# A change to a kernel

A Trainium2 kernel in raw Bass. Each change is traced through the code before it is run; then its result is given, and at the end why.

## The inputs

From the reference program:

~~~python
D_MODEL = 1024
BATCH = 1
SEQ = 512
DEPTH = 4
DEC_BATCH = 1
DEC_SEQ = 32
PAST_LEN = 256
CHUNK = 64
EPS = 1e-6
NEG_INF = -1e30
MIXER_PATTERN = ('gla', 'band_attn', 'rglru')
GLA_HEADS = 4
GLA_DK = D_MODEL // 2 // GLA_HEADS
GLA_DV = D_MODEL // GLA_HEADS
GLA_GATE_RANK = 16
GLA_GATE_TAU = 16.0
GLA_IN = 2 * GLA_HEADS * GLA_DK + 2 * GLA_HEADS * GLA_DV
ATT_HEADS = 16
ATT_DH = D_MODEL // ATT_HEADS
ATT_PREV_CHUNKS = 8
ATT_BAND = ATT_PREV_CHUNKS * CHUNK
ATT_MAX_REL = 128
LRU_WIDTH = ((4 * D_MODEL // 3 + 255) // 256) * 256
LRU_BLOCKS = 16
LRU_BLOCK = LRU_WIDTH // LRU_BLOCKS
CONV_WIDTH = 4
LRU_C = 8.0
D_FF = ((8 * D_MODEL // 3 + 255) // 256) * 256
kernel_name = 'hybrid_streaming_encoder_step'
~~~

The reference program's inputs, by name, type and shape:

~~~text
x_prompt: float32 [1, 512, 1024]
x_sample: float32 [1, 32, 1024]
state_l0_gla: float32 [1, 4, 128, 256]
cache_l1_k: float32 [1, 256, 16, 64]
cache_l1_v: float32 [1, 256, 16, 64]
state_l2_h: float32 [1, 1536]
state_l2_conv: float32 [1, 3, 1536]
state_l3_gla: float32 [1, 4, 128, 256]
l0_norm_mix: float32 [1024]
l0_gla_w_in: float32 [1024, 3072]
l0_gla_w_gate_a: float32 [1024, 16]
l0_gla_w_gate_b: float32 [16, 512]
l0_gla_b_gate: float32 [512]
l0_gla_head_norm: float32 [256]
l0_gla_w_out: float32 [1024, 1024]
l0_norm_ffn: float32 [1024]
l0_ffn_w_in: float32 [1024, 5632]
l0_ffn_w_out: float32 [2816, 1024]
l1_norm_mix: float32 [1024]
l1_att_w_qkv: float32 [1024, 3072]
l1_att_rel_bias: float32 [16, 257]
l1_att_w_out: float32 [1024, 1024]
l1_norm_ffn: float32 [1024]
l1_ffn_w_in: float32 [1024, 5632]
l1_ffn_w_out: float32 [2816, 1024]
l2_norm_mix: float32 [1024]
l2_lru_w_in: float32 [1024, 3072]
l2_lru_conv_w: float32 [4, 1536]
l2_lru_conv_b: float32 [1536]
l2_lru_w_rgate: float32 [16, 96, 96]
l2_lru_b_rgate: float32 [1536]
l2_lru_w_igate: float32 [16, 96, 96]
l2_lru_b_igate: float32 [1536]
l2_lru_lambda: float32 [1536]
l2_lru_w_out: float32 [1536, 1024]
l2_norm_ffn: float32 [1024]
l2_ffn_w_in: float32 [1024, 5632]
l2_ffn_w_out: float32 [2816, 1024]
l3_norm_mix: float32 [1024]
l3_gla_w_in: float32 [1024, 3072]
l3_gla_w_gate_a: float32 [1024, 16]
l3_gla_w_gate_b: float32 [16, 512]
l3_gla_b_gate: float32 [512]
l3_gla_head_norm: float32 [256]
l3_gla_w_out: float32 [1024, 1024]
l3_norm_ffn: float32 [1024]
l3_ffn_w_in: float32 [1024, 5632]
l3_ffn_w_out: float32 [2816, 1024]
final_norm: float32 [1024]
~~~

## The kernel

This version passes the check below. Parts that the changes do not touch are left out, as marked.

~~~python
from contextlib import ExitStack
import concourse.bass as bass
from concourse import mybir
F32 = mybir.dt.float32
F32R = mybir.dt.float32r
U32 = mybir.dt.uint32
ALU = mybir.AluOpType
ACT = mybir.ActivationFunctionType
AX = mybir.AxisListType
ds = bass.ds
P = 128
D_MODEL, SEQ, DEC_SEQ, PAST = 1024, 512, 32, 256
TOK = SEQ + DEC_SEQ
HALF = TOK // 2
XT = D_MODEL // P
EPS = 1e-6
NEG_INF = -1e30
GLA_HEADS, GLA_DK, GLA_DV, GATE_RANK, GATE_TAU = 4, 128, 256, 16, 16.0
GATE_ROWS = 6 * GATE_RANK
CHUNK = 64
NCHUNK = SEQ // P
QT = SEQ // P
VT = GLA_DV // P
ATT_HEADS, ATT_DH, MAX_REL = 16, 64, 128
PAIRS = ATT_HEADS // 2
REL = 2 * MAX_REL + 1
BT_ROW = SEQ + P
CT = PAST // P
# ... lines 29 to 35 stand in the diff
LRU_W, LRU_BLK, CONV_W, LRU_C = 1536, 96, 4, 8.0
LT = LRU_W // P
GT = 3
NGROUP = LT // GT
CPAD = CONV_W - 1
GATE_TILES = [[(0, 0), (1, 0)], [(0, 1), (1, 1), (2, 1)], [(1, 2), (2, 2)]]
GATE_LIST = [t for row in GATE_TILES for t in row]
GATE_SIDE = {(1, 0): (slice(0, 64), slice(0, 128)), (0, 1): (slice(96, 128), slice(0, 64)),
             (2, 1): (slice(0, 32), slice(64, 128)), (1, 2): (slice(64, 128), slice(0, 128))}
GATES_APART = [(0, (0,)), (1, (0,)), (0, (1,)), (1, (1,)), (0, (2,)), (1, (2,))]
GATES_PAIRED = [(0, (0, 2)), (1, (0, 2)), (0, (1,)), (1, (1,))]
def gate_parts(g):
    return GATES_PAIRED if g else GATES_APART
def gates_done(g):
    return len(GATES_APART) + (g - 1) * len(GATES_PAIRED) if g else 0
def gate_read(g, w, t):
    return 2 * GT * g + [(v, n) for v, tiles in gate_parts(g) for n in tiles].index((w, t)) + 1
CW = TOK + CPAD + 1
CH = CW // 2
CS = SEQ + CPAD
LRU_PERIOD = 2 * GT * XT
LRU_BLOCKS = 2 * LT
LRU_OUT = [(0, 0, LT - GT), (1, 0, LT), (0, LT - GT, LT)] + [(m, 0, LT) for m in range(2, XT)]
LRU_OUT_K = [k1 - k0 for _, k0, k1 in LRU_OUT]
# ... lines 60 to 69 left out
KMAX = 12
KQ = XT // 2
# ... lines 72 to 116 left out
def encoder_step(nc, d, o, layers=4):
# ... lines 118 to 130 left out
    with ctx:
        def sb(name, shape, dt=F32, c=ctx):
            return c.enter_context(nc.sbuf_tensor(name, shape, dt))
        def sem(name):
            return ctx.enter_context(nc.semaphore(name))
        x = sb("x", [P, XT, TOK])
        xg_hi = sb("xg_hi", [P, XT, TOK], F32R)
# ... lines 138 to 140 left out
        w_his, w_los = sb("w_hi", [P, 2 * KMAX + KQ, P], F32R), sb("w_lo", [P, 2 * KMAX + KQ, P], F32R)
        w_hi, w_lo = ([t[:, s * (KMAX + KQ):s * (KMAX + KQ) + KMAX, :] for s in range(2)] for t in (w_his, w_los))
# ... lines 143 to 154 left out
        rstd = sb("rstd", [P, TOK])
# ... lines 156 to 183 left out
        def make_gla(a):
            b = {n: a("gla_" + n, [P, TOK]) for n in
                 ("q", "k", "z", "mn", "ez", "b", "eb", "enb", "ekd", "ke", "kd", "inv", "sq0", "sq1")}
            b["yv"] = b["q"]
            b["wb_in"], b["low_in"] = b["sq0"][0:GATE_ROWS, 0:GLA_HEADS * GLA_DK], b["sq1"][0:GATE_ROWS, :]
            b["qe"] = [a(f"gla_qe{c}", [P, TOK]) for c in range(2)]
            b["dec"] = [a(f"gla_dec{c}", [P, NCHUNK + 1]) for c in range(2)]
            for n in ("v", "r", "o"):
                b[n] = a("gla_" + n, [P, VT, TOK])
            b.update(low=a("gla_low", [GATE_ROWS, TOK], F32R), wb=a("gla_wb", [GATE_ROWS, GLA_HEADS * GLA_DK], F32R),
# ... lines 194 to 228 left out
        ST, FF, GL, AT, LR, EN = (with_region(m) for m in
                                  (make_start, make_ffn, make_gla, make_att, make_lru, make_end))
        slot = [ctx.enter_context(nc.psum_tensor(f"slot{s}", [P, 2, 512], F32)) for s in range(2)]
        aux = [ctx.enter_context(nc.psum_tensor(f"aux{i}", [P, 2, 512], F32)) for i in range(2)]
        A0, A1, A2, A3 = (aux[i // 2][:, i % 2, :] for i in range(4))
        def halves(ap):
            return ap.rearrange("p (a n) -> p a n", a=2)
        def one(t, m, cols=slice(0, TOK), rows=slice(0, P)):
            return t[rows, ds(m, 1), cols].rearrange("p a n -> p (a n)")
        bias_dram = nc.dram_tensor("bias_scratch", (ATT_HEADS, BT_ROW), F32).ap()
        s_vec, s_rel, s_bs = sem("vec_rows_in"), sem("rel_in"), sem("bias_stored")
        s_xr, s_g0 = [sem(f"x_rows_in{t}") for t in range(QT + 1)], sem("first_gain_in")
        s_wlo1, s_whi1, s_x0a, s_rsq = sem("w_lo_first"), sem("w_hi_first"), sem("x_start_act"), sem("row_squares")
        s_vk, s_pk = sem("vector_consts"), sem("pool_consts")
        s_vt, s_vc = sem("vectors_turned"), sem("vectors_ready")
        s_raw = [sem(f"raw_in{s}") for s in range(2)]
        s_mid, s_bm = sem("gla_mid"), sem("gla_b_from_mid")
        s_hi, s_lo, s_mm, s_free = sem("w_hi"), sem("w_lo"), sem("block_done"), sem("block_read")
        s_xt, s_x0, s_xhi, s_xlo = sem("x_turned"), sem("x_start"), sem("xg_hi"), sem("xg_lo")
        s_xsq, s_xad, s_sq = sem("x_square"), sem("square_added"), sem("squares_summed")
        s_st1, s_rms, s_inv, s_st2, s_rstd = (sem(n) for n in ("mean_mm", "rms", "inv_rms", "inv_spread", "inv_ready"))
        s_sg, s_h, s_hhi, s_hlo = sem("ffn_silu"), sem("ffn_h"), sem("h_hi"), sem("h_lo")
        s_rawb, s_ws, s_wh, s_wl, s_pr = (sem("seven_" + n) for n in ("raw_b_in", "w_sums", "w_hi", "w_lo", "product"))
        s_out7, s_dcp, s_tact, s_tdve, s_xd = sem("seven_summed"), sem("seven_d_b_copied"), sem("t_act"), sem("t_dve"), sem("x_from_scaled")
        s_wb, s_gm, s_z, s_abs, s_exp, s_ln, s_mn, s_g, s_b, s_e, s_df, s_ekd = (sem("gla_" + n) for n in (
            "gate_b_in", "gate_mm", "z", "abs", "exp", "ln", "min", "g", "cumsum", "exps", "diff", "exp_kd"))
        s_qe, s_ke, s_kd, s_vtm, s_vte, s_kdm, s_kde, s_atm, s_ate, s_um, s_s, s_om, s_oe, s_sil = (sem("gla_" + n) for n in (
# ... lines 256 to 262 stand in the diff
        s_kc = [sem(f"att_cache_in{c}") for c in range(2)]
        s_btm, s_tm, s_te, s_kvo, s_sm, s_sc, s_p, s_iv, s_pn, s_ptm, s_pte, s_pvm, s_ahi, s_alo = (
            sem("att_" + n) for n in ("bias_masked", "turned", "turned_read", "kv_out", "score_mm",
                                      "score", "prob", "inv_sum", "prob_normed", "prob_turned", "prob_read",
                                      "pv_mm", "y_hi", "y_lo"))
        s_qkh, s_qkl = sem("att_qk_hi"), sem("att_qk_lo")
        s_last, s_lastx = sem("att_last_pair_mm"), sem("att_last_pair_added")
        s_pad, s_gw0, s_gin, s_gelu, s_cst, s_c0, s_tap, s_tail, s_gmm, s_gsg, s_th, s_ta, s_w, s_sqr, s_ix, s_u, s_scan, s_htail = (
            sem("lru_" + n) for n in ("pad", "gate_zero", "gate_in", "gelu", "conv_state", "conv0", "taps", "x_tail",
                                      "gate_mm", "sigmoid", "tanh", "exps", "w", "sqrt", "ix", "u", "scan", "h_tail"))
        s_lyv, s_lyhi, s_lylo, s_tlm, s_tlr, s_tlo, s_le, s_l = (sem("lru_" + n) for n in (
            "y", "y_hi", "y_lo", "tail_turned", "tail_rows", "tail_out", "lam_exp", "lam"))
        s_xf, s_ym, s_ye, s_yd, s_ya, s_yo = (sem(n) for n in (
            "end_x_gain", "end_turned", "end_rows", "end_scaled_dve", "end_scaled_act", "y_out"))
        s_eh, s_ea, s_esq, s_exf, s_esum, s_est, s_erms, s_einv, s_etn = (sem("end_part_" + n) for n in (
            "mm", "x", "square", "x_gain", "squares_summed", "mean_mm", "rms", "inv_rms", "turned"))
        s_hp = sem("head_square")
        def one3(t, n, a, b, parts=slice(0, P)):
            return t[parts, ds(n, 1), a:b].rearrange("p a n -> p (a n)")
        ORDER = ["mix_in", "mix_out", "up0", "down0", "up1", "down1"]
        END_BANKS = ((A3, A2), (A0, A1))
        END_PARTS = ((slice(2 * P, TOK), (2, 3, QT)), (slice(0, 2 * P), (0, 1)))
        END_LAST = (XT - 1) * P
        END_AT = {0: A0[:, 0:P], 2: A0[:, P:2 * P], QT: A0[:, 2 * P:3 * P], 1: A1[:, 0:P], 3: A1[:, P:2 * P]}
        SCORE_BANK = (A0, A1)
        QK_COLS = (("q", slice(DEC_SEQ, TOK)), ("k", slice(0, SEQ)))
        TURN_W = [P, 2 * P, 0, 0, (CT + 1) * DEC_SEQ]
        def turn_bank(t, e):
            return (A3, A2)[e] if t in (2, 3) else A3[:, e * TURN_W[t]:(e + 1) * TURN_W[t]]
        def item(t):
            return (ALL, (t + 1) * P) if t < QT else (SAMPLE, PAST + DEC_SEQ)
        def heads_at(n):
            return [(h, n - GLA_STEPS * h) for h in range(GLA_HEADS) if 0 <= n - GLA_STEPS * h < 3 * GLA_STEPS]
# ... lines 296 to 301 stand in the diff
        def gate_slots(g):
            return {0: (50, 52, 57, 60, 62, 65), NGROUP - 1: (50, 53, 55, 57)}.get(g, (50, 54, 57, 59))
        def gate_bank(g, part, t):
            return aux[part % 2 if t == 1 or not g else t // 2]
        OUTER_BANK = (A1, A2, A3, A1, A0)
        GLA_STEPS = 4 * XT
        GLA_BLOCKS = 6 * GLA_HEADS + 1
        R0 = 4 * GLA_HEADS + 1
        def w3(name):
            return d[name].rearrange("(k p) n -> p k n", p=P)
        def gain(name, m):
            return vec_a[:, ds(m + COL_A[name], 1)]
        def norm_after(i, what):
            if what == "mix_out":
                return f"l{i}_norm_ffn"
            return f"l{i + 1}_norm_mix" if i < last else "final_norm"
        def norm_no(i, name):
            if name == "mix_out":
                return stat_of[i, "ffn"]
            return stat_of[i + 1, "mix"] if i < last else stat_of["final"]
        def next_k(i, name):
# ... lines 323 to 329 left out
            return "low" if MIXERS[i + 1] == "gla" else XT
# ... lines 331 to 333 left out
        def up_banks(hf, u, p0):
            pair = aux if u % 2 == 0 and (hf or u) else slot
# ... lines 336 to 352 left out
        def raw4(at, n):
            r, _, rest = w_raw(at)
            return tiles4(r, rest + n * KQ)
        def raw_apart(at):
            r, _, rest = w_raw(at)
# ... lines 358 to 360 left out
        X_BANKS = [slot[m // 2][:, m % 2, :] for m in range(4)] + [A0, A1, A2, A3]
        X_BY_ACT = (3, 5, 6, 7)
        def low_part(par, n):
            at = w_hi[par][:, 0:XT, 0:GATE_ROWS].rearrange("p k (c n) -> p k c n", n=2 * GATE_RANK)
# ... lines 365 to 370 left out
        def _(sp):
# ... lines 372 to 408 left out
            for i in range(layers):
                pre, kind = f"l{i}_", MIXERS[i]
# ... lines 411 to 442 left out
                elif kind == "att":
# ... lines 444 to 473 left out
                    sp.wait_ge(s_mm, b0 + 1)
# ... lines 475 to 545 left out
        def _(act):
# ... lines 547 to 549 left out
            def split(b, par, kt):
# ... lines 551 to 553 left out
                if not (isinstance(b, int) and b < 2):
                    act.wait_ge(s_mm, b - 1)
                if kt == "low":
                    act.activation(low_part(par, 0), low_raw(par), ACT.Copy).then_inc(s_hi, 1)
                else:
                    act.activation(w_hi[par][:, 0:kt, :], raw[par][:, 0:kt, :], ACT.Copy).then_inc(s_hi, 1)
            def xg_split(m, norm):
                act.activation(one(xg_hi, m), one(x, m), ACT.Copy, scale=gain(norm, m)).then_inc(s_xhi, 1)
# ... lines 562 to 585 left out
            split(0, 0, "low")
            act.wait_ge(s_vc, 1)
            def first_weights(part):
                tiles = slice(part * XT // 2, (part + 1) * XT // 2)
                act.wait_ge(s_raw[1], 16)
                act.activation(w_hi[1][:, tiles, :], raw[1][:, tiles, :], ACT.Copy).then_inc((s_whi1, s_hi)[part], 1)
# ... lines 592 to 624 left out
            def gla(i, b0):
# ... lines 626 to 655 left out
                def v_rows(h, j):
# ... lines 657 to 660 left out
                    ins = act.activation(GL["v_t"][:, 0:QT, vj], (A0, A1)[j][:, :].rearrange("p (t n) -> p t n", n=P), ACT.Copy)
# ... lines 662 to 665 left out
                def o_read(h, j):
                    q, sq, bank = h + 4 * gl, GL[("sq0", "sq1")[j]], (A0, A1)[j]
                    act.wait_ge(s_om, 2 * q + j + 1)
                    act.wait_ge(s_on, 2 * q)
                    act.wait_ge(s_hst, q)
                    if j:
                        for n in range(VT):
                            cols = slice(n * DEC_SEQ, (n + 1) * DEC_SEQ)
                            act.activation(GL["o"][:, n, SEQ:TOK], A2[:, cols], ACT.Copy)
                            act.activation(GL[("sq0", "sq1")[n]][:, SEQ:TOK], A2[:, cols], ACT.Square)
                    act.activation(GL["o"][:, j, 0:SEQ], bank[:, :], ACT.Copy)
                    act.activation(sq[:, 0:SEQ], bank[:, :], ACT.Square).then_inc(s_oe, 1)
                def head_rms(h):
                    q = h + 4 * gl
                    act.wait_ge(s_hst, q + 1)
                    act.wait_ge(s_on, 2 * q)
                    act.activation(GL["inv"][:, 0:SEQ], A0[:, :], ACT.Sqrt, bias=eps[:, 0:1])
                    act.activation(GL["inv"][:, SEQ:TOK], A1[:, 0:DEC_SEQ], ACT.Sqrt, bias=eps[:, 0:1]).then_inc(s_hrt, 1)
                def silu(m):
                    act.wait_ge(s_free, b0 + R0 + m + 1)
                    act.activation(GL["r"][:, m % 2, :], GL["r"][:, m % 2, :], ACT.Silu).then_inc(s_sil, 1)
                def y_split(m):
# ... lines 688 to 694 stand in the diff
                    if n == 35:
                        kd_rows(h)
                    if n in (38, 40):
                        v_rows(h, (38, 40).index(n))
                    if n in (58, 62):
                        o_read(h, (58, 62).index(n))
                    if n == 67:
                        head_rms(h)
                if b0:
# ... lines 704 to 713 stand in the diff
                        split(b0 + b + 1, (b0 + b + 1) % 2, XT)
                    if k == 2 and b > R0:
                        silu(b - 1 - R0)
                    if k == 5 and b > R0:
                        y_split(b - 1 - R0)
                    for h, m in heads_at(n):
                        head_step(h, m)
                silu(XT - 1)
                y_split(XT - 1)
            def attention(i, b0):
                def probs(j, t):
                    z, (rows, w) = j * ITEMS + t, item(t)
                    for e in range(2):
                        r = 2 * (t % 2) + e
                        act.wait_ge(s_sc, 2 * z + e + 1)
                        if z >= 2:
                            act.wait_ge(s_ptm, z - 1)
                        act.activation(AT["p"][r][rows, 0:w], AT["sc"][e][rows, 0:w], ACT.Exp, bias=AT["nmax"][rows, r:r + 1],
                                       scale=-1.0, accum_out=AT["tot"][rows, r:r + 1]).then_inc(s_p, 1)
                def high_part(j, n):
                    name, cols = QK_COLS[n]
# ... lines 735 to 984 left out
            def hi_sums(at, b, prev):
                act.wait_ge(s_ws, 3 * s_no[at] + 1)
                act.wait_ge(s_mm, b - 1)
                act.activation(tiles8(w_his, w_slots(b % 2)[0]), tiles8(FF["s"], 0), ACT.Copy).then_inc(s_wh, 1)
            def hi_a11(at, b, prev):
# ... lines 990 to 992 left out
                else:
                    act.wait_ge(s_mm, b)
                act.activation(tiles4(w_his, w_slots(b % 2)[4]), raw4(at, 1), ACT.Copy).then_inc(s_wh, 1)
            def hi_more_sums(at, b, prev):
# ... lines 997 to 999 left out
                else:
                    act.wait_ge(s_mm, b - 1)
                act.activation(tiles8(w_his, min(w_slots(b % 2)[2:4])), tiles8(FF["s"], 2 * KQ), ACT.Copy).then_inc(s_wh, 1)
            def hi_rest(at, b):
                act.wait_ge(s_mm, b)
                act.activation(tiles_apart(w_his, w_slots(b % 2)[5]), raw_apart(at), ACT.Copy).then_inc(s_hi, 2)
                raw_used(at, b)
            def copy_product(at, p0, which):
# ... lines 1008 to 1013 left out
                else:
                    act.wait_ge(s_mm, pair_at(*at) + 1)
# ... lines 1016 to 1116 left out
        def _(dve):
# ... lines 1118 to 1126 left out
            def split(b, par, kt):
# ... lines 1128 to 1130 left out
                if kt == "low":
                    dve.tensor_tensor(low_part(par, 1), low_raw(par), low_part(par, 0).bitcast(F32),
                                      ALU.subtract).then_inc(s_lo, 1)
                else:
                    dve.tensor_tensor(w_lo[par][:, 0:kt, :], raw[par][:, 0:kt, :], w_hi[par][:, 0:kt, :].bitcast(F32),
                                      ALU.subtract).then_inc(s_lo, 1)
# ... lines 1137 to 1140 left out
            def xg_split(m, norm, u):
                dve.wait_ge(s_xhi, u + 1)
                dve.scalar_tensor_tensor(one(xg_lo, m), one(x, m), gain(norm, m), one(xg_hi, m).bitcast(F32),
                                         ALU.mult, ALU.subtract).then_inc(s_xlo, 1)
            def read(b, par, dst, rows=P):
                dve.wait_ge(s_mm, b + 1)
                dve.tensor_tensor(halves(dst), slot[par][0:rows, :, 0:HALF], halves(rstd[0:rows, :]),
                                  ALU.mult).then_inc(s_free, 1)
# ... lines 1149 to 1168 left out
            split(0, 0, "low")
# ... lines 1170 to 1182 left out
            def decays_of_lru():
                e, z, z2, poly, tmp, low = lam_t
# ... lines 1185 to 1209 left out
                step(dve.tensor_scalar(low[:, :], lam, 0.0, LRU_C, ALU.min, ALU.mult))
                yield
                dve.tensor_tensor(lru_c8[:, :], low[:, :], tmp[:, :], ALU.add).then_inc(s_l, 1)
                dve.wait_ge(s_l, 1)
                dve.tensor_scalar(lru_c16[:, :], lru_c8[:, :], 2.0, None, ALU.mult).then_inc(s_l, 1)
            def gla(i, b0):
                gl = gla_no[i]
                bg, hn = COL_A[f"l{i}_gla_b_gate"], COL_A[f"l{i}_gla_head_norm"]
                def take(n):
# ... lines 1219 to 1231 left out
                    read(b, b % 2, dst)
# ... lines 1233 to 1241 left out
                def cumsum(h):
# ... lines 1243 to 1246 left out
                    dve.tensor_tensor(GL["mn"][:, :], GL["mn"][:, :], GL["ez"][:, :], ALU.subtract).then_inc(s_g, 1)
# ... lines 1248 to 1257 left out
                    dve.tensor_tensor(spans[:, :, 0:CHUNK], spans[:, :, 0:CHUNK],
                                      b_mid[:, :].unsqueeze(2).broadcast_to([P, NCHUNK, CHUNK]), ALU.subtract).then_inc(s_bm, 1)
                    dve.wait_ge(s_bm, q + 1)
                    dve.tensor_tensor(GL["z"][:, 0:SEQ].rearrange("p (c n) -> p c n", n=P),
                                      b_end[:, :].unsqueeze(2).broadcast_to([P, NCHUNK, P]), spans, ALU.subtract)
                    dve.tensor_tensor(GL["z"][:, SEQ:TOK], GL["b"][:, TOK - 1:TOK].broadcast_to([P, DEC_SEQ]),
                                      GL["b"][:, SEQ:TOK], ALU.subtract).then_inc(s_df, 1)
# ... lines 1265 to 1292 left out
                    elif c == 0:
                        dve.wait_ge(s_om, 2 * q)
                        dve.tensor_copy(GL["s"][:, 0, :], u).then_inc(s_s, 1)
                    else:
                        dve.wait_ge(s_s, n)
                        dve.scalar_tensor_tensor(GL["s"][:, c, :], GL["s"][:, c - 1, :], dec[:, c:c + 1], u,
                                                 ALU.mult, ALU.add).then_inc(s_s, 1)
                def head_inv(h):
                    q = h + 4 * gl
                    dve.wait_ge(s_hrt, q + 1)
                    dve.reciprocal(GL["inv"][:, :], GL["inv"][:, :]).then_inc(s_hn, 1)
                def o_norm(h, j):
                    dve.wait_ge(s_hn, h + 4 * gl + 1)
                    dve.scalar_tensor_tensor(GL["on"][:, 2 * h + j, :], GL["o"][:, j, :], vec_a[:, hn + j:hn + j + 1],
                                             GL["inv"][:, :], ALU.mult, ALU.mult).then_inc(s_on, 1)
                def gated(m):
                    dve.wait_ge(s_sil, gl * XT + m + 1)
                    dve.wait_ge(s_on, gl * XT + m + 1)
                    dve.tensor_tensor(GL["yv"][:, :], GL["on"][:, m, :], GL["r"][:, m % 2, :], ALU.mult).then_inc(s_yv, 1)
                def y_rest(m):
                    dve.wait_ge(s_yhi, gl * XT + m + 1)
# ... lines 1314 to 1320 stand in the diff
                    if n == 28:
                        q_decayed(h)
                    if n == 35:
                        mask(h)
                    if n == 37:
                        mask_sample(h)
                    if n == 46:
                        state(h, NCHUNK)
                    if n == 47:
                        state(h, 0)
                        state(h, 1)
                    if n in (49, 51):
                        state(h, (n - 45) // 2)
                    if n == 69:
                        head_inv(h)
                    if n in (70, 71):
# ... lines 1337 to 1345 stand in the diff
                    gate_weights()
                    stat_take(stat_of[i, "mix"], rstd)
                    read(b0, b0 % 2, GL["low_in"], GATE_ROWS)
                    split(b0 + 2, b0 % 2, XT)
# ... lines 1350 to 1365 stand in the diff
                for n in range(XT, XT * (GLA_BLOCKS - 1)):
                    b, k = n // XT + 1, n % XT
                    if k == 0:
                        take(b - 1)
                    if k == 2:
                        split(b0 + b + 1, (b0 + b + 1) % 2, XT)
                    if k == 4 and b > R0:
                        gated(b - 1 - R0)
                    if k == 6 and b > R0:
                        y_rest(b - 1 - R0)
                    for h, m in heads_at(n):
                        head_step(h, m)
                take(GLA_BLOCKS - 1)
                gated(XT - 1)
                y_rest(XT - 1)
            def attention(i, b0):
                def take(n):
                    b, (j, part) = b0 + n, (n // 3, n % 3)
                    dst = AT[("q", "k", "v")[part]][j % 2]
                    if j >= 2:
                        dve.wait_ge(s_sm, (j - 1) * 2 * ITEMS)
                        dve.wait_ge(s_tm, (j - 1) * 3)
                    if part:
                        read(b, b % 2, dst[:, :])
                    else:
                        dve.wait_ge(s_mm, b + 1)
                        dve.scalar_tensor_tensor(halves(dst[:, ::-1]), slot[b % 2][:, :, 0:HALF], -ATT_DH ** -0.5,
                                                 halves(rstd[:, :]), ALU.mult, ALU.mult).then_inc(s_free, 1)
# ... lines 1394 to 1406 left out
                def low_part(j, n):
                    name, cols = QK_COLS[n]
                    dve.wait_ge(s_qkh, 2 * j + n + 1)
                    dve.tensor_tensor(AT[name + "_lo"][:, :], AT[name][j % 2][:, cols], AT[name + "_hi"][:, :].bitcast(F32),
                                      ALU.subtract).then_inc(s_qkl, 1)
# ... lines 1412 to 1419 left out
                def out_lo(j):
                    dve.wait_ge(s_ahi, j + 1)
                    dve.tensor_tensor(AT["y_lo"][:, j, 0:SEQ], A2[:, :], AT["y_hi"][:, j, 0:SEQ].bitcast(F32), ALU.subtract)
                    dve.tensor_tensor(AT["y_lo"][:, j, SEQ:TOK], A3[:, 0:DEC_SEQ],
                                      AT["y_hi"][:, j, SEQ:TOK].bitcast(F32), ALU.subtract).then_inc(s_alo, 1)
# ... lines 1425 to 1436 left out
                stat(stat_of[i, "mix"], rstd)
# ... lines 1438 to 1467 left out
                for m in range(EARLY):
                    if m < EARLY - 1:
                        dve.wait_ge(s_last, m + 1)
                    else:
                        dve.wait_ge(s_mm, out + EARLY + 1)
                    dve.tensor_tensor(halves(one(x, m)), slot[(out + EARLY + m) % 2][:, :, 0:HALF], halves(one(x, m)),
# ... lines 1474 to 1486 left out
            def add_out(b0, n, m):
                b = b0 + 3 * PAIRS + n
                dve.wait_ge(s_mm, b + 1)
                dve.tensor_tensor(halves(one(x, m)), slot[b % 2][:, :, 0:HALF], halves(one(x, m)), ALU.add).then_inc(s_free, 1)
# ... lines 1491 to 1497 left out
            def lru(i, b0):
                def take(b):
                    part, n = LRU_ORDER[b]
                    if part == 0:
                        read(b0 + b, (b0 + b) % 2, LR["gate"][:, n % GT, :])
                        return
                    ps, xp, cut = slot[(b0 + b) % 2], LR["xp"][n % 2], SEQ - HALF
                    dve.wait_ge(s_mm, b0 + b + 1)
                    if n >= 2:
                        dve.wait_ge(s_tail, n - 1)
                    dve.tensor_tensor(xp[:, CPAD:CPAD + HALF], ps[:, 0, 0:HALF], rstd[:, 0:HALF], ALU.mult)
                    dve.tensor_tensor(xp[:, CPAD + HALF:CPAD + SEQ], ps[:, 1, 0:cut], rstd[:, HALF:SEQ], ALU.mult)
                    dve.tensor_tensor(xp[:, CPAD + CS:CPAD + CS + DEC_SEQ], ps[:, 1, cut:HALF], rstd[:, SEQ:TOK],
# ... lines 1511 to 1539 left out
                def y_lo(n):
                    dve.wait_ge(s_lyhi, n + 1)
                    dve.wait_ge(s_htail, n + 1)
                    dve.tensor_tensor(LR["y_lo"][:, n, :], LR["gate"][:, n % GT, :], LR["y_hi"][:, n, :].bitcast(F32),
                                      ALU.subtract).then_inc(s_lylo, 1)
# ... lines 1545 to 1565 left out
                stat(stat_of[i, "mix"], rstd)
# ... lines 1567 to 1585 left out
                def add(n):
                    m = LRU_OUT[n][0]
                    dve.wait_ge(s_mm, out + n + 1)
                    dve.tensor_tensor(halves(one(x, m)), slot[(out + n) % 2][:, :, 0:HALF], halves(one(x, m)),
# ... lines 1590 to 1601 left out
            def last_project(i, b0, kt):
                for m in range(XT - 1):
                    split(b0 + m + 1, (b0 + m + 1) % 2, kt)
                    dve.wait_ge(s_mm, b0 + m + 1)
                    if m:
                        dve.wait_ge(s_xd, XT * (2 * i + 1) + m)
                    dve.tensor_tensor(FF["y"][:, 0:2, :], slot[(b0 + m) % 2][:, :, 0:HALF], halves(rstd[:, :]),
# ... lines 1609 to 1612 left out
                for c, (cols, tiles) in enumerate(END_PARTS):
                    dve.wait_ge(s_eh, c + 1)
                    dve.tensor_tensor(FF["u"][:, cols], slot[(b0 + m) % 2][:, c, 0:cols.stop - cols.start], rstd[:, cols],
# ... lines 1616 to 1632 left out
            def project_out(i, name, b0, kt):
# ... lines 1634 to 1636 left out
                def two(m2, nxt):
                    for j in range(2):
# ... lines 1639 to 1645 left out
                        dve.wait_ge(s_mm, b + 1)
                        if scaled:
                            if j:
                                dve.wait_ge(s_xd, m + split_tiles(i, name) - XT)
                            dve.tensor_tensor(FF["y"][:, 2 * j:2 * j + 2, :], slot[(p0 + j) % 2][:, :, 0:HALF], halves(rstd[:, :]),
# ... lines 1651 to 1653 left out
                        else:
                            dve.tensor_tensor(halves(one(x, m)), slot[(p0 + j) % 2][:, :, 0:HALF], halves(one(x, m)),
# ... lines 1656 to 1685 left out
            def lo_sums(at, b):
                to = w_slots(b % 2)[0]
                dve.wait_ge(s_wh, 3 * s_no[at] + 1)
                dve.tensor_tensor(tiles8(w_los, to), tiles8(FF["s"], 0), tiles8(w_his, to).bitcast(F32),
                                  ALU.subtract).then_inc(s_wl, 1)
            def lo_a11(at, b, n):
                to = w_slots(b % 2)[4]
                dve.wait_ge(s_wh, 3 * s_no[at] + n)
                dve.tensor_tensor(tiles4(w_los, to), raw4(at, 1), tiles4(w_his, to).bitcast(F32),
                                  ALU.subtract).then_inc(s_wl, 1)
            def lo_more_sums(at, b, n):
                to = min(w_slots(b % 2)[2:4])
                dve.wait_ge(s_wh, 3 * s_no[at] + n)
                dve.tensor_tensor(tiles8(w_los, to), tiles8(FF["s"], 2 * KQ), tiles8(w_his, to).bitcast(F32),
                                  ALU.subtract).then_inc(s_wl, 1)
            def lo_rest(at, b):
                to = w_slots(b % 2)[5]
                dve.wait_ge(s_hi, b + 2)
                dve.tensor_tensor(tiles_apart(w_los, to), raw_apart(at), tiles_apart(w_his, to).bitcast(F32),
                                  ALU.subtract).then_inc(s_lo, 2)
# ... lines 1706 to 1722 left out
            def scale_g(at, b, p0):
                dve.wait_ge(s_mm, b + 2)
                ab = up_banks(at[1], at[2], p0)[1]
                dve.tensor_tensor(FF["y"][:, 0, :], ab[:, 0, 0:HALF], rstd[:, 0:HALF], ALU.mult).then_inc(s_free, 2)
                dve.wait_ge(s_out7, 5 * s_no[at] + 3)
                dve.tensor_tensor(FF["y"][:, 1, :], FF["y"][:, 1, :], rstd[:, HALF:TOK], ALU.mult).then_inc(s_out7, 1)
# ... lines 1729 to 1731 left out
            def product(i, hf, u, kinds):
# ... lines 1733 to 1737 left out
                else:
                    dve.wait_ge(s_mm, b + 2)
                    dve.tensor_tensor(FF["y"][:, 2:4, :], up_banks(hf, u, p0)[1][:, :, 0:HALF], FF["y"][:, 0:2, :],
                                      ALU.mult).then_inc(s_free, 1)
            def h_low(i, hf, u):
                dve.wait_ge(s_hhi, (2 * i + hf) * FH + u + 1)
                dve.tensor_tensor(one(FF["h_lo"], u), FF["u"], one(FF["h_hi"], u).bitcast(F32), ALU.subtract).then_inc(s_hlo, 1)
            def t_sum(i, q):
# ... lines 1746 to 1751 left out
                dve.tensor_tensor(tq[:, 0:2, :], xq[:, 0:4:3, :], xq[:, 1:2, :].broadcast_to([P, 2, HALF]),
                                  ALU.subtract).then_inc(s_tdve, 1)
                dve.wait_ge(s_tdve, at + 1)
                dve.scalar_tensor_tensor(tq[:, 2, :], xq[:, 3, :], -1.0, tq[:, 0, :], ALU.mult, ALU.subtract).then_inc(s_tdve, 1)
                dve.wait_ge(s_tdve, at + 2)
                dve.scalar_tensor_tensor(tq[:, 3, :], tq[:, 2, :], -1.0, xq[:, 2, :], ALU.mult, ALU.subtract).then_inc(s_tdve, 1)
            def t_low(i, q):
                dve.wait_ge(s_tact, 8 * i + T_HI_AT[q])
                dve.tensor_tensor(one4(FF["t_lo"], q), FF["tq"][q % 2][:, :, :], one4(FF["t_hi"], q).bitcast(F32),
                                  ALU.subtract).then_inc(s_tdve, 1)
# ... lines 1762 to 1768 left out
            def up_window(i, hf, u, kinds):
# ... lines 1770 to 1782 left out
                if hf == 0 and u == 0:
# ... lines 1784 to 1788 left out
                    stat_take(stat_of[i, "ffn"], rstd)
# ... lines 1790 to 1818 left out
                dve.wait_ge(s_mm, b + 1)
                dve.tensor_tensor(FF["y"][:, 0:2, :], up_banks(hf, u, p0)[0][:, :, 0:HALF], halves(rstd[:, :]),
# ... lines 1821 to 1843 left out
        def _(pe):
# ... lines 1845 to 1849 left out
            for n in range(WARM_UP):
# ... lines 1851 to 1870 left out
            def k_step(par, k, kt, hi, lo, k0=0, bank=None):
                for w, a, at in ((w_hi, hi, 0), (w_hi, lo, 1), (w_lo, hi, 2)):
                    for hf in range(2):
                        ins = pe.matmul((slot[par] if bank is None else bank)[:, hf, 0:HALF], w[par][:, k, :], a[:, k0 + k, hf * HALF:(hf + 1) * HALF],
                                        start=(k == 0 and at == 0), stop=(k == kt - 1 and at == 2))
                return ins
            def low_step(par, k):
                for a in (xg_hi, xg_lo):
                    for hf in range(2):
                        ins = pe.matmul(slot[par][0:GATE_ROWS, hf, 0:HALF], w_hi[par][:, k, 0:GATE_ROWS],
                                        a[:, k, hf * HALF:(hf + 1) * HALF], start=(k == 0 and a is xg_hi),
                                        stop=(k == XT - 1 and a is xg_lo))
                return ins
            def mm_block(b, par, kt, hi, lo, ready=None, hooks={}, between=None, low=False, bank=None, free=None):
# ... lines 1885 to 1887 left out
                for k in range(kt):
# ... lines 1889 to 1892 left out
                    ins = low_step(par, k) if low else k_step(par, k, kt, hi, lo, bank=bank)
                    if k == kt - 1:
                        ins.then_inc(s_mm, 1)
                    if between:
                        between(k)
            def whole_block(b, par, kt, hi, lo, bank=None, free=None):
                to = slot[par] if bank is None else bank
# ... lines 1900 to 1902 left out
                for hf in range(2):
                    cols = slice(hf * HALF, (hf + 1) * HALF)
                    for w, a, at in ((w_hi, hi, 0), (w_hi, lo, 1), (w_lo, hi, 2)):
# ... lines 1906 to 1910 left out
                ins.then_inc(s_mm, 1)
# ... lines 1912 to 1922 left out
            def first_two(i, b0, k, seen, low=False):
                p0 = b0 % 2
                hooks = {SUM_AT: lambda: stat_sum(k, mean_x)}
                mm_block(b0, p0, XT, xg_hi, xg_lo, ready=(s_xlo, lambda n: seen + n + 1), hooks=hooks, low=low)
                mm_block(b0 + 1, 1 - p0, XT, xg_hi, xg_lo, hooks={SPREAD_AT: lambda: stat_spread(k)})
            def first_pair(b0):
                pe.wait_ge(s_lo, 1)
                pe.wait_ge(s_x0, 2)
                for k in range(XT):
                    pe.wait_ge(s_xlo, k + 1)
                    ins = low_step(b0 % 2, k)
                    if k == XT - 1:
                        ins.then_inc(s_mm, 1)
                        pe.wait_ge(s_x0a, len(X_BY_ACT))
                        stat_spread(0)
                    if k == 1:
                        pe.wait_ge(s_wlo1, 1)
                        pe.wait_ge(s_x0, 3)
                        pe.wait_ge(s_x0a, 1)
                        k_step((b0 + 1) % 2, 0, XT, xg_hi, xg_lo)
                    if k == XT // 2:
                        pe.wait_ge(s_wlo1, 2)
                    if 0 < k < XT - 1:
# ... lines 1946 to 1951 stand in the diff
                    q = h + 4 * gl
# ... lines 1953 to 1960 stand in the diff
                    wb = GL["wb"][:, h * P:(h + 1) * P]
                    pe.matmul(A2[:, 0:HALF], wb, GL["low"][:, 0:HALF], start=True, stop=True)
                    pe.matmul(A3[:, 0:HALF], wb, GL["low"][:, HALF:TOK], start=True, stop=True).then_inc(s_gm, 1)
                def turn_kd(h):
                    q = h + 4 * gl
                    pe.wait_ge(s_kd, q + 1)
                    pe.wait_ge(s_z, q + 1)
                    for t in range(QT):
                        ins = turn(A3[:, t * P:(t + 1) * P], GL["kd"][:, t * P:(t + 1) * P])
                    ins.then_inc(s_kdm, 1)
                def scores(h):
                    q = h + 4 * gl
                    pe.wait_ge(s_qe, q + 1)
                    pe.wait_ge(s_ke, q + 1)
                    pe.wait_ge(s_oe, 2 * q)
                    for t in range(QT):
                        cols = slice(t * P, (t + 1) * P)
                        ins = pe.matmul(A2[:, cols], GL["ke"][:, cols], GL["qe"][h % 2][:, cols], start=True, stop=True)
                    ins.then_inc(s_atm, 1)
                def scores_sample(h):
                    pe.wait_ge(s_ate, 2 * (h + 4 * gl) + 1)
                    pe.matmul(A2[0:DEC_SEQ, 0:DEC_SEQ], GL["ke"][:, SEQ:TOK], GL["qe"][h % 2][:, SEQ:TOK],
                              start=True, stop=True).then_inc(s_asm, 1)
                def turn_v(h, j):
# ... lines 1985 to 1987 left out
                    for t in range(QT):
                        ins = turn((A0, A1)[j][:, t * P:(t + 1) * P], GL["v"][:, j, t * P:(t + 1) * P])
# ... lines 1990 to 2006 left out
                    pe.matmul(OUTER_BANK[c][:, 0:GLA_DV], GL["kd_t"][rows, c, :], GL["v_t"][rows, c, :],
                              start=True, stop=True).then_inc(s_um, 1)
                def out(h, j, t):
                    q, bank, vj = h + 4 * gl, (A0, A1)[j], slice(j * P, (j + 1) * P)
                    qe = GL["qe"][h % 2]
                    if j == 0:
                        pe.wait_ge(s_s, q * (NCHUNK + 1) + t + 1)
                    elif t == 0:
                        pe.wait_ge(s_s, (q + 1) * (NCHUNK + 1))
                        for n in range(VT):
                            cols, vn = slice(n * DEC_SEQ, (n + 1) * DEC_SEQ), slice(n * P, (n + 1) * P)
                            pe.matmul(A2[:, cols], GL["v_t"][0:DEC_SEQ, QT, vn], GL["at_s"][:, :], start=True, stop=False)
                            pe.matmul(A2[:, cols], s_in[:, vn], qe[:, SEQ:TOK], start=False, stop=True)
                    ins = pe.matmul(bank[:, t * P:(t + 1) * P], GL["v_t"][:, t, vj], GL["at"][:, t, :], start=True, stop=(t == 0))
                    if t:
                        cols = slice(t * P, (t + 1) * P)
                        ins = pe.matmul(bank[:, cols], GL["s"][:, t - 1, vj], qe[:, cols], start=False, stop=True)
                    if t == QT - 1:
                        ins.then_inc(s_om, 1)
                def mean_sq(h):
                    pe.wait_ge(s_hp, h + 4 * gl + 1)
# ... lines 2028 to 2034 stand in the diff
                        scores(h)
                    if n == 37:
                        scores_sample(h)
                        turn_v(h, 0)
                    if n == 39:
                        turn_v(h, 1)
                    if n == 46:
                        outer(h, NCHUNK)
                        outer(h, 0)
                        outer(h, 1)
                    if n == 48:
                        outer(h, 2)
                        outer(h, 3)
                    if n in (55, 57, 59, 61):
                        m = 2 * (55, 57, 59, 61).index(n)
                        for at in (m, m + 1):
                            out(h, at // QT, at % QT)
                    if n == 66:
                        mean_sq(h)
                if i == 0:
                    first_pair(b0)
                else:
                    first_two(i, b0, stat_of[i, "mix"], XT * 2 * i, low=True)
# ... lines 2058 to 2062 left out
                for b in range(2, GLA_BLOCKS):
                    mm_block(b0 + b, (b0 + b) % 2, XT, xg_hi, xg_lo, between=steps(b))
                return GL["y_hi"], GL["y_lo"], (s_ylo, lambda n: gl * XT + n + 1)
            def attention(i, b0):
# ... lines 2067 to 2162 left out
                def part(n, between=None):
                    mm_block(b0 + n, (b0 + n) % 2, XT, xg_hi, xg_lo, between=between)
# ... lines 2165 to 2169 left out
                for n, kt in enumerate(ATT_OUT):
# ... lines 2171 to 2173 left out
                    if n == EARLY:
                        pe.wait_ge(s_alo, XT)
                        for m in range(EARLY):
# ... lines 2177 to 2181 left out
                            ins.then_inc(s_last if m < EARLY - 1 else s_mm, 1)
# ... lines 2183 to 2185 left out
                    for k in range(kt):
# ... lines 2187 to 2189 left out
                        if k == kt - 1:
                            ins.then_inc(s_mm, 1)
                        if n < EARLY:
                            step(PAIRS, n * (XT - 1) + k)
            def last_pair(par, wp, m):
                for w, a, n in ((w_hi, AT["y_hi"], 0), (w_hi, AT["y_lo"], 1), (w_lo, AT["y_hi"], 2)):
                    for hf in range(2):
                        ins = pe.matmul(slot[par][:, hf, 0:HALF], w[wp][:, m, :], a[:, XT - 1, hf * HALF:(hf + 1) * HALF],
                                        start=(n == 0), stop=(n == 2))
                return ins
            def lru(i, b0):
                def gate(g, part):
# ... lines 2202 to 2216 left out
                    for hf, cols in halves_at:
                        for t in tiles:
                            for k in (k for k, _ in GATE_TILES[t] if k != t):
# ... lines 2220 to 2230 left out
                for n in range(2, LRU_BLOCKS):
                    mm_block(b0 + n, (b0 + n) % 2, XT, xg_hi, xg_lo, between=lambda k: step(n * XT + k))
                out = b0 + LRU_BLOCKS
                for n, (m, k0, k1) in enumerate(LRU_OUT):
# ... lines 2235 to 2240 left out
                    ins.then_inc(s_mm, 1)
# ... lines 2242 to 2253 left out
            def last_project(b0, q0):
# ... lines 2255 to 2262 left out
                for c, (cols, tiles) in enumerate(END_PARTS):
                    for k in range(FH):
                        for w, a, at in ((w_hi, FF["h_hi"], 0), (w_hi, FF["h_lo"], 1), (w_lo, FF["h_hi"], 2)):
                            ins = pe.matmul(slot[par][:, c, 0:cols.stop - cols.start], w[par][:, k, :], a[:, k, cols],
# ... lines 2267 to 2290 left out
            def seven_products(i, hf, u, b):
# ... lines 2292 to 2306 left out
                def from_x(k0, half):
                    cols = slice(half * HALF, (half + 1) * HALF)
                    return (lambda k: xg_hi[:, k0 + k, cols]), (lambda k: xg_lo[:, k0 + k, cols])
# ... lines 2310 to 2317 left out
                times(b_, at[2], *from_t(2), True, True, (s_wl, third)).then_inc(s_mm, 1)
# ... lines 2319 to 2325 left out
                times(a, at[6], *from_x(KQ, 0), False, True, (s_lo, b + 2)).then_inc(s_mm, 1)
# ... lines 2327 to 2334 left out
            for i in range(layers):
# ... lines 2336 to 2340 left out
                for hf in range(2):
                    b0 = base[i, f"up{hf}"]
                    kinds = up_kinds(i, hf, layers)
                    for u, kind in enumerate(kinds):
# ... lines 2345 to 2351 left out
                        else:
                            for j, bank in enumerate(up_banks(hf, u, b0 % 2)):
                                whole_block(b + j, (b0 + j) % 2, XT, xg_hi, xg_lo, bank=bank,
# ... lines 2355 to 2361 left out
        def _(pool):
# ... lines 2363 to 2381 left out
            for part, (ready, count) in enumerate(((s_whi1, 1), (s_hi, 2))):
                tiles = slice(part * XT // 2, (part + 1) * XT // 2)
                pool.wait_ge(ready, count)
                pool.tensor_tensor(w_lo[1][:, tiles, :], raw[1][:, tiles, :], w_hi[1][:, tiles, :].bitcast(F32),
                                   ALU.subtract).then_inc(s_wlo1, 1)
# ... lines 2387 to 2398 left out
            def gla(i, b0):
# ... lines 2400 to 2402 left out
                else:
                    pool.wait_ge(s_mm, b0)
                for n in range(6):
                    pool.dma_start(GL["wb_in"][n * GATE_RANK:(n + 1) * GATE_RANK, :], d[f"l{i}_gla_w_gate_b"]).then_inc(s_wb, 16)
# ... lines 2407 to 2426 left out
            def attention(i, b0):
# ... lines 2428 to 2434 left out
                pool.tensor_tensor(w_lo[b % 2][:, 0:XT, :], raw[b % 2][:, 0:XT, :], w_hi[b % 2][:, 0:XT, :].bitcast(F32),
                                   ALU.subtract).then_inc(s_lo, 1)
                return ((s_kvo, 64 * PAIRS),)
            def lru(i, b0):
                conv_state = vec_c[:, :].rearrange("p (r c) -> p r c", c=LT)
                pool.wait_ge(s_mm, b0 + 1)
# ... lines 2441 to 2500 left out
~~~

## The check

Each version is built for the chip and then run in the instruction-level simulator with its race detector on. The run must end, and the outputs must be finite and agree with the reference within bounds. A version can fail by a data race, a semaphore race, a deadlock, NaN or inf, wrong values, a read of memory that it has not written, or a refusal by the build. The simulator fills memory that was never written with NaN and refuses most reads of bytes that still belong to an earlier tile. The race detector takes semaphore waits and drains, with what follows from them, as order. Queue order serves between TensorE's matmuls and transposes, except in the row-tile case below; on another engine it does not order a compute instruction's write after an earlier compute instruction's read, whatever the distance. It also counts as data races, when nothing orders them, two engines on one PSUM bank and 32-partition quadrant, reads included; two matmuls from different row tiles of one tiling mode into one bank and quadrant; and two Pool instructions in which different Q7 cores both read or both write the same 16 partitions, the cores being counted from each operand's start partition. A wait on an engine's compute instruction covers its earlier compute instructions. Most reads of SBUF or PSUM bytes last written under another tensor's name are refused, padding included.

## Change 1, to the kernel above

~~~diff
--- before.py
+++ after.py
@@ -29,7 +29,7 @@
 ITEMS = QT + 1
 ALL, SAMPLE = slice(0, P), slice(P - DEC_SEQ, P)
 PAIR_STEPS = 3 * XT
-WARM_UP = 8
+WARM_UP, FILL = 8, 6
 SUM_AT, SPREAD_AT = 6, 2
 EARLY = 5
 ATT_OUT = [XT - 1] * EARLY + [EARLY] + [XT] * (XT - EARLY)
@@ -256,7 +256,7 @@
             "qe", "ke", "kd", "v_turned", "v_rows", "kd_turned", "kd_rows", "scores", "masked", "outer", "state",
             "o_mm", "o_read", "silu"))
         s_asm = sem("gla_sample_scores")
-        s_wbh, s_wbl, s_lwh, s_lwl = (sem("gla_" + n) for n in ("gate_b_hi", "gate_b_lo", "low_hi", "low_lo"))
+        s_gbh, s_gbl, s_lown = (sem("gla_" + n) for n in ("gate_b_then_low_hi", "gate_b_then_low_lo", "low_scaled"))
         s_at0, s_sin, s_sout, s_hst, s_hrt, s_hn, s_on, s_yv, s_yhi, s_ylo = (sem("gla_" + n) for n in (
             "at_zero", "state_in", "state_out", "head_mean", "head_rms", "head_inv", "o_normed", "y", "y_hi", "y_lo"))
         s_bt = [sem(f"att_bias_in{c}") for c in range(2)]
@@ -296,6 +296,8 @@
         def due(n, first, every):
             return (n - first) // every if n >= first and (n - first) % every == 0 and (n - first) // every < ITEMS else None
         GATE_RING = (A0, A1, A3)
+        def gate_late(i, h):
+            return 6 if i == 0 and h == 0 else 0
         def groups_at(n):
             at = [(g, n + LRU_PERIOD // 2 - LRU_PERIOD * g) for g in range(NGROUP)]
             return [(g, m) for g, m in at if (LRU_PERIOD // 2 if g == 0 else 0) <= m < 3 * LRU_PERIOD]
@@ -688,7 +690,7 @@
                     act.wait_ge(s_yv, gl * XT + m + 1)
                     act.activation(GL["y_hi"][:, m, :], GL["yv"][:, :], ACT.Copy).then_inc(s_yhi, 1)
                 def head_step(h, n):
-                    if n == 11:
+                    if n == 11 + gate_late(i, h):
                         gate(h)
                     if n == 26:
                         decays(h)
@@ -704,10 +706,13 @@
                     split(b0 + 1, (b0 + 1) % 2, XT)
                     stat(stat_of[i, "mix"])
                 act.wait_ge(s_wb, 96 * (gl + 1))
-                act.activation(GL["wb"][:, :], GL["wb_in"], ACT.Copy).then_inc(s_wbh, 1)
+                act.activation(GL["wb"][:, :], GL["wb_in"], ACT.Copy).then_inc(s_gbh, 1)
                 split(b0 + 2, b0 % 2, XT)
-                act.wait_ge(s_free, b0 + 1)
-                act.activation(GL["low"][:, :], GL["low_in"], ACT.Copy).then_inc(s_lwh, 1)
+                if b0:
+                    act.wait_ge(s_free, b0 + 1)
+                else:
+                    act.wait_ge(s_lown, 1)
+                act.activation(GL["low"][:, :], GL["low_in"], ACT.Copy).then_inc(s_gbh, 1)
                 for n in range(XT, XT * (GLA_BLOCKS - 1)):
                     b, k = n // XT + 1, n % XT
                     if k == 1:
@@ -1314,7 +1319,7 @@
                     dve.tensor_tensor(GL["y_lo"][:, m, :], GL["yv"][:, :], GL["y_hi"][:, m, :].bitcast(F32),
                                       ALU.subtract).then_inc(s_ylo, 1)
                 def head_step(h, n):
-                    if n == 10:
+                    if n == 10 + gate_late(i, h):
                         gate_in(h)
                     if n == 22:
                         cumsum(h)
@@ -1337,9 +1342,9 @@
                         o_norm(h, n - 70)
                 mid, end = slice(2 * GATE_RANK, 4 * GATE_RANK), slice(4 * GATE_RANK, GATE_ROWS)
                 def gate_weights():
-                    dve.wait_ge(s_wbh, gl + 1)
+                    dve.wait_ge(s_gbh, 2 * gl + 1)
                     dve.tensor_tensor(GL["wb"][end, :], GL["wb_in"][end, :], GL["wb"][end, :].bitcast(F32),
-                                      ALU.subtract).then_inc(s_wbl, 1)
+                                      ALU.subtract).then_inc(s_gbl, 1)
                 if b0:
                     split(b0 + 1, (b0 + 1) % 2, XT)
                     stat_inv(stat_of[i, "mix"])
@@ -1350,16 +1355,19 @@
                 else:
                     stat_inv(0)
                     gate_weights()
+                    dve.wait_ge(s_mm, 1)
+                    dve.tensor_copy(halves(GL["low_in"]), slot[0][0:GATE_ROWS, :, 0:HALF]).then_inc(s_free, 1)
                     dve.wait_ge(s_hi, 3)
                     dve.wait_ge(s_wlo1, 2)
                     dve.tensor_tensor(w_lo[0][:, 0:XT, :], raw[0][:, 0:XT, :], w_hi[0][:, 0:XT, :].bitcast(F32),
                                       ALU.subtract).then_inc(s_lo, 2)
                     stat_take(0, rstd)
-                    read(0, 0, GL["low_in"], GATE_ROWS)
+                    dve.wait_ge(s_free, 1)
+                    dve.tensor_tensor(GL["low_in"], GL["low_in"], rstd[0:GATE_ROWS, :], ALU.mult).then_inc(s_lown, 1)
                     take_vectors()
-                dve.wait_ge(s_lwh, gl + 1)
+                dve.wait_ge(s_gbh, 2 * gl + 2)
                 dve.tensor_tensor(GL["low"][mid, :], GL["low_in"][mid, :], GL["low"][mid, :].bitcast(F32),
-                                  ALU.subtract).then_inc(s_lwl, 1)
+                                  ALU.subtract).then_inc(s_gbl, 1)
                 dve.wait_ge(s_bs, 16)
                 dve.memset(GL["at"][:, :, :], 0.0)
                 dve.memset(GL["at_s"][:, :], 0.0).then_inc(s_at0, 1)
@@ -1946,6 +1954,8 @@
                         k_step((b0 + 1) % 2, k, XT, xg_hi, xg_lo)
                 k_step((b0 + 1) % 2, XT - 1, XT, xg_hi, xg_lo).then_inc(s_mm, 1)
                 turn_vectors()
+                for _ in range(FILL):
+                    pe.matmul(A1[:, 0:HALF], xg_hi[:, 0, 0:P], xg_hi[:, 0, 0:HALF], start=True, stop=True)
             def gla(i, b0):
                 gl = gla_no[i]
                 def gate(h):
@@ -1953,8 +1963,7 @@
                     if h == 0:
                         if i == 0:
                             pe.wait_ge(s_vc, 4)
-                        pe.wait_ge(s_wbl, gl + 1)
-                        pe.wait_ge(s_lwl, gl + 1)
+                        pe.wait_ge(s_gbl, 2 * gl + 2)
                     else:
                         pe.wait_ge(s_ate, 2 * q)
                         pe.wait_ge(s_vte, 2 * q)
@@ -2028,7 +2037,7 @@
                     pe.matmul(A0[:, :], mean_h[:, :], GL["sq0"][:, 0:SEQ], start=True, stop=True)
                     pe.matmul(A1[:, 0:DEC_SEQ], mean_h[:, :], GL["sq0"][:, SEQ:TOK], start=True, stop=True).then_inc(s_hst, 1)
                 def head_step(h, n):
-                    if n == 9:
+                    if n == 9 + gate_late(i, h):
                         gate(h)
                     if n == 34:
                         turn_kd(h)
~~~

### Trace

1. The hunks, in the diff's order.
 - `FILL = 6` is a new constant.
 - `s_wbh, s_wbl, s_lwh, s_lwl` become `s_gbh, s_gbl, s_lown`.
 - `gate_late` returns 6 for layer 0, head 0.
 - ACT: `gate` moves from n=11 to 17 for that head. The `wb` and `low` copies both increment `s_gbh`. In layer 0 the `low` copy waits on `s_lown`.
 - DVE: `gate_in` moves from 10 to 16. `gate_weights` uses `s_gbh`/`s_gbl`. In layer 0 the block 0 read splits into a `tensor_copy` of `slot[0]` into `low_in` and a later in-place multiply by `rstd`. The last subtract uses `s_gbh` 2gl+2 and `s_gbl`.
 - PE: six matmuls into A1 follow `turn_vectors()`. `gate` waits on `s_gbl` 2gl+2 and moves from 9 to 15.

2. `s_gbh`. Can a wait be met by the wrong increment? Only ACT increments it, first at `wb`, then at `low`. In layer 0 the second copy waits for `s_lown` 1. That comes from a DVE multiply issued after `gate_weights`, whose wait is `s_gbh` 1, so value 1 can only be the `wb` copy. For gl=1 (layer 3) the DVE waits for 3 and 4. ACT's `low` copy there waits for `s_free` b0+1, given by `read(b0, ...)`, which follows `gate_weights()`. This closes at both layers.

3. `s_gbl`. The DVE increments it at `GL["wb"][end, :]` and again at `GL["low"][mid, :]`. PE waits for 2, then for 4. The second subtract has waited for `s_gbh` 2gl+2, so ACT's writes of the other rows of `wb` and `low` are ordered before PE as well. The two removed waits are both replaced by this one.

4. The copy. `low_in` is `sq1[0:96, :]`, 544 columns, viewed as [96, 2, 272]; the source is `slot[0][0:96, :, 0:272]`. The shapes agree. The Trainium skill's PSUM page lets VectorE read PSUM at element-aligned addresses, and the output is fp32 in SBUF. The wait `s_mm` 1 is met by the k=7 `low_step` in `first_pair`. Meanwhile PE writes slot 1 and aux banks, not `slot[0]`. No bank conflict follows from the copy.

5. Does waiting for `s_mm` 1 before the split of block 2 make a cycle? PE's eight `low_step`s need `s_lo` 1, `s_x0`, `s_x0a` 1, eight `s_xlo` and `s_wlo1` 2. The first split precedes `gla`. `s_wlo1` comes from Pool after `s_whi1` and `s_hi` 2, which come from `first_weights` on ACT. The old DVE code also waited there for `s_hi` 3, and ACT's `split(b0 + 2)` waits for `s_mm` b-1 = 1 before that increment. So the DVE already depended on the same PE instruction at this place, and there is no new cycle.

6. `s_free` now reaches 1 at the copy. Block 2 may overwrite slot 0 once the copy has finished, which is right since the multiply reads SBUF only. Block 2's weights still need `s_lo`, whose subtract is unmoved relative to `s_hi` 3. The count stays one for block 0, so `silu` and later thresholds are unaffected.

7. The multiply. `low_in` was written by the same engine; the skill's VectorE page says its DRAIN does not make a read after write safe, so a wait is needed. `dve.wait_ge(s_free, 1)` supplies it, and the first increment of `s_free` is the copy's. For `rstd`, the old sequence was `stat_take(0, rstd)` then `read`, whose only wait was `s_mm` 1, a count that says nothing of `rstd`. The old multiply thus had the same dependency and no order of its own outside `stat_take`, whose body is left out. The new multiply stands at the same place. ACT then waits for `s_lown`, so it reads scaled values, and the DVE's subtract follows ACT.

8. Does the earlier write of `sq1` meet start-up data in the shared region? Before the copy the DVE has passed `stat_inv(0)`, `s_gbh` 1 and `s_mm` 1. PE had waited for `s_wlo1` 2 before block 0 ended, so Pool's compute up to that point is covered too. Of the things the old write also followed, ACT's `split` reads `raw`, and `stat_spread(0)` is PE work whose operand is left out. `turn_vectors` was unordered with the old write as well, by the printed lines, so rows that it reads gain no new exposure. The layout of `make_start` is left out; no printed line shows an overlap.

9. The fill matmuls. Operands are `xg_hi` F32R tiles, 128 by 128 and 128 by 272, the kinds `k_step` already uses; output is 272 fp32 columns, within one bank. `xg_hi[:, 0]` is ordered by the `s_xlo` waits. Earlier use of A1 is X_BANKS[5], read by ACT; `pe.wait_ge(s_x0a, len(X_BY_ACT))` comes before. Later A1 writers, such as `turn_v(h, 1)`, are on PE.

10. Is a DVE read of A1 still pending, from `stat_take(0)` or `take_vectors`? The banks of `stat_spread` and `turn_vectors` are left out. `stat_spread(0)` stands behind all four ACT reads, tiles 3, 5, 6, 7; the last two are A2 and A3. A result in A0/A1 would not need those, so A2/A3 is suggested. `gate` of head 0, which writes A2 and A3, waits for `s_vc` 4, which suggests vectors there also. Neither is proof; a vectors bank in A1 would be a race, and no printed line says so.

11. The later gate. PE at n=15 is b=2, k=7, after block 2's increment. DVE n=16 is k=0, b=3: `take(2)` needs `s_mm` 3, already issued, then `gate_in`. ACT n=17 is k=1: `split(4)` needs `s_mm` 3, then `gate`. PE's block 3 needs the split of block 3, at DVE n=10, and `take(1)` at n=8, both before the new place. Block 4's DVE split is at n=18, after `gate_in`, whose input PE gave at 15. No engine waits on a later step of its own.

12. Order within the head still holds: `gate` at 17 precedes `cumsum` at 22 and `decays` at 26. The next head begins its gate at PE n=41, with no shift. In layer 3 the shift is 0. Pool's steps are left out, but no printed wait of the moved range depends on them.

13. Later reuse of `sq1`: ACT writes it in `o_read` after `s_om`, which follows PE's `gate`, which follows `s_gbl` 2. The last reads of `low_in` are thus covered.

14. Weighing: every printed chain closes. The riskiest new access is the fill into A1; its known earlier reader is closed by `pe.wait_ge(s_x0a, len(X_BY_ACT))`, with the unseen vector bank as the remaining doubt. The early copy is closed by `s_mm` 1 and `s_free` 1. The forecast is a pass, with a race on A1 as the next candidate.

Verdict before the run: it passes the check (chance of passing: 75 in 100).

### Result

The version passed the check. It also gave the right result on a Trainium2 chip.

## Why change 1 passed

A near version failed with a data race:

~~~text
RaceCondition: Single-core race (core 0)
WRITE(w_hi) without proper synchronization with prior op READ(w_hi) which is PE instruction #143, but this WRITE is only synchronized with PE instructions through #134.
Prior Instruction I-11303 :  PE Matmult out=[dt.float32@aux0_set+512:[[1024, 128], [1, 272]]] in=[dt.float32r@xg_hi_set:[[4352, 128], [1, 272]], dt.float32r@w_hi_set+2048:[[3584, 128], [1, 128]]] start_tensor_calc=True stop_tensor_calc=True tile_size=(128, 128) tile_position=(0, 0) 
[cut]
~~~

From that version to this one:

~~~diff
--- before.py
+++ after.py
@@ -1956,5 +1956,5 @@
                 turn_vectors()
                 for _ in range(FILL):
-                    pe.matmul(A1[:, 0:HALF], w_hi[(b0 + 1) % 2][:, 0, :], xg_hi[:, 0, 0:HALF], start=True, stop=True)
+                    pe.matmul(A1[:, 0:HALF], xg_hi[:, 0, 0:P], xg_hi[:, 0, 0:HALF], start=True, stop=True)
             def gla(i, b0):
                 gl = gla_no[i]
~~~

The risk lies in what the six fill matmuls read. They stand after `k_step((b0 + 1) % 2, XT - 1, XT, xg_hi, xg_lo).then_inc(s_mm, 1)`, which brings `s_mm` to 2 in layer 0, and none of them increments a semaphore.

In the near version the weights were `w_hi[1]`. ACT's split of block 3 rewrites that half after only `act.wait_ge(s_mm, b - 1)`, that is 2, which covers PE through that `k_step` but not the fills. The message fits: a PE matmul #143 into `aux0_set+512` (A1) reads `w_hi_set+2048`, which is 16 tiles of 128 elements, the start of `w_hi[1]`. The write is ordered only through PE #134. The message does not name the writer; it is likely that split, with #134 the incrementing `k_step`.

Here both operands are `xg_hi[:, 0, ...]`. The calls of ACT's `xg_split` are left out, but every block of this mixer reads `xg_hi`, so it is rewritten only afterwards, for the next norm. Before that, ACT has passed `act.wait_ge(s_om, 2 * q + j + 1)` in `o_read`, on PE instructions issued after the fills. The check's rule decides: a wait on an engine's compute instruction covers its earlier compute instructions, not its later ones.

The trace in hindsight. The forecast was right. Steps 2 to 7 close the split read and the merged semaphores by printed waits, apart from the order of `rstd`, which step 7 leaves to the unprinted `stat_take`.

Step 9 checked who writes `xg_hi` and who used A1 before, but never who next overwrites the fills' operands. That is the hazard on which the near version failed, so the pass was argued without its main reason.

Step 8 rested on the unseen start-up layout, and step 10 guessed the banks of `stat_spread` and `turn_vectors`. Step 11 inferred PE's numbering, since `steps` is left out. The pass settles for the checker that no race arises from A1 or `sq1`.

To carry over. When filler matmuls are added after a block's incrementing matmul, find for each operand the next writer and its wait: a buffer released by that earlier increment may be overwritten while the filler still reads it.
